# A change to a kernel

A Trainium2 kernel in Tile. Each change is traced through the code before it is run; then its result is given, and at the end why.

## The inputs

From the reference program:

~~~python
D_MODEL = 1024
BATCH = 1
SEQ = 512
DEPTH = 1
HEAD_DIM = 64
GRID_W = 64
NA_HEADS = 8
NA_WIN_ROWS = 8
NA_WIN_COLS = 16
NA_QCOL_BLOCK = 16
NA_KCOL_BLOCK = NA_QCOL_BLOCK + NA_WIN_COLS
DIL_CONFIGS = ((128, 1), (512, 4), (2048, 16))
DIL_HEADS_PER_GROUP = 4
DIL_N_GROUPS = len(DIL_CONFIGS)
DIL_QBLOCK = 64
ROT_DIM = HEAD_DIM // 4
ROPE_THETA = 500000.0
NA_WIDTH = NA_HEADS * HEAD_DIM
DIL_WIDTH = DIL_N_GROUPS * DIL_HEADS_PER_GROUP * HEAD_DIM
DIL_OUT_WIDTH = DIL_HEADS_PER_GROUP * HEAD_DIM
IN_WIDTH = 3 * NA_WIDTH + 3 * DIL_WIDTH + 2 * D_MODEL
PEER_HEADS = 8
PEER_NKEYS = 128
PEER_NEXPERTS = PEER_NKEYS * PEER_NKEYS
PEER_QDIM = 256
PEER_TOPK = 16
PEER_CHUNK = 256
PLE_DIM = 256
RMS_EPS = 1e-6
DEPTH_2 = 2
CHUNK = 64
N_EVEN = (DEPTH_2 + 1) // 2
N_ODD = DEPTH_2 // 2
DIFF_HEADS = 4
DIFF_HEAD_DIM = 64
DIFF_V_DIM = 2 * DIFF_HEAD_DIM
DIFF_WIDTH = DIFF_HEADS * DIFF_V_DIM
Q_BLOCK = 128
POOL_WINDOWS = (2, 4, 8, 16)
POOL_GROUPS = len(POOL_WINDOWS)
def setup_inputs(seed=0):
    out = dict(first_inputs(seed))
    for name, value in second_inputs(seed + 1).items():
        if name != "x":
            out[name + "_2"] = value
    return out
def setup_inputs(seed=0):
    import zlib
    import numpy as np
    out = dict(_drawn_inputs(seed))
    spreads = {}
    factors = {'qk_norm_dil': 2.931,
     'norm_ple': 3.419,
     'norm_final_2': 8.08,
     'ab_lambda_2': 3.387,
     'ab_subln_2': 5.201,
     'gla_b_gk_2': 3.288,
     'gla_norm_2': 27.522,
     'norm_ffn_2': 3.887}
    for name, (base, spread) in spreads.items():
        noise = np.random.default_rng([zlib.crc32(name.encode()), seed]).standard_normal(out[name].shape)
        drawn = base * np.exp(spread * noise) if base else spread * noise
        out[name] = jnp.asarray(drawn.astype(out[name].dtype))
    for name, factor in factors.items():
        out[name] = (out[name] * factor).astype(out[name].dtype)
    return out
~~~

## The kernel

This version passes the check below. Parts that the changes do not touch are left out, as marked.

~~~python
import itertools
import math
from contextlib import ExitStack
import numpy as np
import concourse.bass as bass
import concourse.tile as tile
from concourse import mybir
F32 = mybir.dt.float32
F32R = mybir.dt.float32r
F16 = mybir.dt.float16
I32 = mybir.dt.int32
U32 = mybir.dt.uint32
AF = mybir.ActivationFunctionType
OP = mybir.AluOpType
AX = mybir.AxisListType
PSUM = bass.MemoryType.PSUM
D = 1024
T = 512
EPS = 1e-6
SUMS, SPREAD = 21, 24
NA_TICKS, D_TICKS = (2,), (1, 1, 2)
AB_ORDER = [(w[0], int(w[1])) for w in "q0 k0 q1 k1 q2 k2 q3 k3 v0 v1 v2 v3 u3 u2 u1 u0".split()]
AB_OUT = [(w[0], int(w[1])) for w in "a0 a1 a2 a3 b3 b2 b1 b0".split()]
NEG = -1.0e30
SP = 128
ND = T - SP
class Net:
    def __init__(self, tc, ctx, a, units):
        self.tc, self.nc, self.a = tc, tc.nc, a
        P = lambda name, bufs, **k: ctx.enter_context(tc.tile_pool(name=name, bufs=bufs, **k))
        self.cpool = P("const", 1)
        self.wraw = P("wraw", 4)
        self.wsp = P("wsp", 3)
        self.hp = P("hp", 16)
        self.xp = P("xp", 8)
        self.st = P("st", 8)
        self.ps = P("ps", 1, space=PSUM)
        ctx.enter_context(tc.manual_schedule())
        self.n_names = 0
        self.units = units
        self.loaded = self.hi_to = self.lo_to = self.taken = 0
        self.raw, self.hl = {}, {}
        self.hi_eng, self.lo_eng = "act", "dve"
        self.chains, self.launchers = [], []
        self.n_mm = 6
        self.width = T
        self.mm_done, self.timed, self.pend = 0, [], None
    def nm(self, s="t"):
        self.n_names += 1
        return f"{s}{self.n_names}"
    def psum(self, tag, shape=(128, 512)):
        bufs = {"mm": 2, "s": 2, "pt": 2, "o": 1, "n": 1}[tag]
        return self.ps.tile(list(shape), F32, tag=tag, bufs=bufs, name=self.nm(tag))
    def slot(self, s="t", dt=F32):
        return self.slots.tile([128, 512], dt, tag="slot", name=self.nm(s))
    def pairs(self, n, s):
        return [(self.slot(s, F32R), self.slot(s, F32R)) for _ in range(n)]
    def small(self, n, s="s"):
        return self.st.tile([128, n], F32, tag=f"small{n}", name=self.nm(s))
    def const(self, name, shape, dt=F32):
        return self.cpool.tile(list(shape), dt, tag=name, name=name)
    def load_const(self, name, eng):
        src = self.a[name]
        t = self.const("c_" + name, src.shape)
        eng.dma_start(t, src)
        return t
    def _load(self, eng=None):
        i = self.loaded
        if i < len(self.units):
            t = self.wraw.tile([128, 1024], F32, tag="raw", name=self.nm("raw"))[:, 0:self.units[i].shape[-1]]
            (eng or self.nc.sync).dma_start(t, self.units[i])
            self.raw[i] = t
        self.loaded += 1
    def _hi(self):
        i = self.hi_to
        if i < len(self.units):
            h = self.wsp.tile([128, 1024], F32R, tag="wh", name=self.nm("wh"), bufs=4)[:, 0:self.raw[i].shape[-1]]
            self.round_hi(h, self.raw[i], self.hi_eng)
            self.hl[i] = h
        self.hi_to += 1
    def _lo(self):
        i = self.lo_to
        if i < len(self.units):
            r, h = self.raw.pop(i), self.hl[i]
            l = self.wsp.tile([128, 1024], F32R, tag="wl", name=self.nm("wl"))[:, 0:r.shape[-1]]
            eng = self.nc.gpsimd if self.lo_eng == "pool" else self.nc.vector
            eng.tensor_tensor(l, r, h.bitcast(F32), OP.subtract)
            self.hl[i] = (h, l)
        self.lo_to += 1
    def round_hi(self, h, x, eng="act"):
        if eng == "act":
            self.nc.scalar.activation(h, x, AF.Copy)
        else:
            self.nc.vector.tensor_copy(h, x)
    def take(self):
        i = self.taken
        while self.lo_to <= i + 2:
            while self.hi_to <= self.lo_to:
                self._hi()
            self._lo()
        while self.hi_to <= i + 3:
            self._hi()
        while self.loaded <= i + 6:
            self._load()
        self.taken += 1
        return self.hl.pop(i)
    def later(self, f, n=1):
        def gen():
            yield n
            f()
        self.spawn(gen())
    def hilo(self, x, hi, lo, eng="act", lag=False):
        self.round_hi(hi, x, eng)
        f = lambda: self.nc.vector.tensor_tensor(lo, x, hi.bitcast(F32), OP.subtract)
        self.later(f) if lag else f()
    def act_tile(self):
        return self.hp.tile([128, 1024], F32R, tag="a", name=self.nm("a"))
    def halves(self, t):
        b = t.bitcast(F16)
        return b[:, 0:1024], b[:, 1024:2048]
    def act_tiles(self, n):
        t = [self.act_tile() for _ in range(n)]
        return [(v[:, 0:512], v[:, 512:1024]) for v in t]
    def spawn(self, gen):
        self.chains.append([0, gen])
        self._step(self.chains[-1])
    def _step(self, ch):
        try:
            ch[0] = next(ch[1]) or 1
        except StopIteration:
            ch[0] = None
    def tick(self):
        for ch in list(self.chains) + self.launchers[:1]:
            ch[0] -= 1
            if ch[0] <= 0:
                self._step(ch)
        self.chains = [c for c in self.chains if c[0] is not None]
        self.launchers = [c for c in self.launchers if c[0] is not None]
    def drain(self):
        while self.chains or self.launchers:
            self.tick()
    def wait_for(self, d, i):
        def get():
            while i not in d:
                self.tick()
            return d[i]
        return get
    def launch(self, units, make, ticks):
        def gen():
            for u, n in zip(units, itertools.cycle(ticks)):
                self.spawn(make(u))
                if n:
                    yield n
        self.launchers.append([1, gen()])
    def mm3(self, ps, wh, wl, act, cols):
        K = len(act)
        for k in range(K):
            ah, al = act[k]() if callable(act[k]) else act[k]
            w = cols(wh, k)
            self.nc.tensor.matmul(ps, w, ah, start=(k == 0), stop=False)
            self.nc.tensor.matmul(ps, w, al, start=False, stop=False)
            self.nc.tensor.matmul(ps, cols(wl, k), ah, start=False, stop=(k == K - 1))
            self.counted()
    def counted(self, n=3):
        self.n_mm += n
        self.mm_done += n
        while self.timed and self.timed[0][0] <= self.mm_done:
            self.timed.pop(0)[1]()
        if self.n_mm >= 12:
            self.n_mm -= 12
            self.tick()
    def at(self, n, f):
        self.timed.append((self.mm_done + n, f))
        self.timed.sort(key=lambda e: e[0])
    def linear(self, act, n_tiles, evac):
        K = len(act)
        per = 1024 // (128 * K)
        c = 0
        while c < n_tiles:
            wh, wl = self.take()
            for s in range(min(per, n_tiles - c)):
                ps = self.psum("o" if self.pend == [] else "mm")[:, 0:self.width]
                self.mm3(ps, wh, wl, act,
                         lambda w, k: w[:, (k * per + s) * 128:(k * per + s + 1) * 128])
                if self.pend is None:
                    evac(c, ps)
                else:
                    self.pend.append((evac, c, ps))
                c += 1
    def norm_begin(self, gain):
        self.gain = gain
        self.g_act = self.act_tiles(8)
        self.ss = self.cpool.tile([128, 512], F32, tag="ss", name=self.nm("ss"))
        self.lows = []
# ... lines 195 to 199 left out
        def lo():
            nc.vector.scalar_tensor_tensor(l, x, g, h.bitcast(F32), OP.mult, OP.subtract)
# ... lines 202 to 215 left out
    def norm_sums(self):
        ps = self.psum("n")
        for i in range(4):
            self.nc.tensor.matmul(ps[:, i:i + 1], self.ss[:, i * 128:(i + 1) * 128], self.ones[:, 0:1], start=True, stop=True)
        self.rtok = self.keep(4, "rtok")
        self.rsqrt(self.rtok, ps[:, 0:4], 1.0 / D)
        return self.expand(self.rtok)
    def norm_spread(self, e):
        self.rstd = self.cpool.tile([128, 512], F32, tag="rstd", name=self.nm("rstd"))
        self.nc.scalar.activation(self.rstd, self.spread_ps(e), AF.Copy)
    def norm_start(self, hook=None, sums=SUMS, spread=SPREAD):
        def first():
            e = self.norm_sums()
            self.at(spread, lambda: second(e))
        def second(e):
            self.norm_spread(e)
            pend, self.pend = self.pend, None
            if hook is not None:
                hook()
            for evac, c, ps in pend:
                evac(c, ps)
        self.pend = []
        self.at(sums, first)
    def expand(self, r):
        e = self.slot("sp")
        self.nc.vector.tensor_copy(e.rearrange("p (i n) -> p i n", i=4), r[:, :, None].to_broadcast([128, 4, 128]))
        return e
    def spread_ps(self, e):
        ps = self.psum("n")
        for i in range(4):
            self.nc.tensor.transpose(ps[:, i * 128:(i + 1) * 128], e[:, i * 128:(i + 1) * 128], self.ident)
        return ps
    def rsqrt(self, out, x, scale, eps=EPS):
        self.rsqrt_b(out, *self.rsqrt_a(x, scale, eps))
    def rsqrt_a(self, x, scale, eps=EPS):
        nc = self.nc
        n = x.shape[-1]
        v, y = self.small(n), self.small(n)
        nc.vector.tensor_scalar(v, x, scale, eps, OP.mult, OP.add)
        nc.scalar.activation(y, v, AF.Sqrt)
        return v, y
    def rsqrt_b(self, out, v, y):
        nc = self.nc
        nc.vector.reciprocal(y, y)
        nc.vector.tensor_tensor(v, v, y, OP.mult)
        nc.vector.tensor_tensor(v, v, y, OP.mult)
        nc.vector.tensor_scalar(v, v, -0.5, 1.5, OP.mult, OP.add)
        nc.vector.tensor_tensor(out, y, v, OP.mult)
    def keep(self, n, s):
        return self.cpool.tile([128, n], F32, tag=s, name=self.nm(s))
    def setup(self):
        nc = self.nc
        self.gains = self.load_const("gains", self.nc.sync)
        self.x = [self.xp.tile([128, 512], F32, tag="x", name=self.nm("x")) for c in range(8)]
        io = self.cpool.tile([128, 512], F32, tag="ss", name="io")[:, 0:128]
# ... lines 271 to 281 left out
    def tok_major(self, ps, out=lambda t: t, in_=lambda t: t):
        t = self.slot("t")
        self.nc.scalar.activation(out(t), in_(ps), AF.Copy)
        yield 2
        pt = self.psum("pt")
        for j in range(4):
            self.nc.tensor.transpose(pt[:, j * 128:(j + 1) * 128], t[:, j * 128:(j + 1) * 128], self.ident)
        return pt
    def v_tok(self, ps, r, dst, out=lambda t: t, in_=lambda t: t):
        def chain():
            pt = yield from self.tok_major(ps, out, in_)
            v = dst()
            self.nc.vector.tensor_tensor(v.rearrange("p (i d) -> p i d", i=4), pt.rearrange("p (i d) -> p i d", i=4),
                                         r()[:, :, None].to_broadcast([128, 4, 128]), OP.mult)
        self.spawn(chain())
    def row_sums(self, ps, cols, sq, start=True, stop=True):
        for i in range(4):
            self.nc.tensor.matmul(ps[:, cols[i]:cols[i] + 1], sq[:, i * 128:(i + 1) * 128], self.ones[:, 0:1],
                                  start=start, stop=stop)
    def mix1(self, ctx):
        nc = self.nc
        self.slots = ctx.enter_context(self.tc.tile_pool(name="slot1", bufs=35))
        gp = ctx.enter_context(self.tc.tile_pool(name="gp1", bufs=2))
        slot, pairs = self.slot, self.pairs
        t2x = lambda s: self.xp.tile([128, 512], F32, tag="x", name=self.nm(s))
# ... lines 307 to 317 left out
        def squares():
            s2 = [self.ss, slot("ss2")]
            for c in range(8):
                sq = s2[c] if c < 2 else slot("sq")
                nc.scalar.activation(sq, self.x[c], AF.Square)
                if c >= 2:
                    nc.vector.tensor_tensor(s2[c % 2], s2[c % 2], sq, OP.add)
                if c == 1:
                    yield 1
            nc.vector.tensor_tensor(self.ss, self.ss, s2[1], OP.add)
# ... lines 328 to 333 left out
        def tables():
            yield 8
            R = rope.rearrange("p (o i d) -> p o i d", o=2, i=4)
            G = fg.rearrange("p (g d) -> p g d", g=3)
# ... lines 338 to 352 left out
        O = {"nat": (nat_out, nat_out), "na": (na_out, na_in), "res": (res_out, res_in)}
# ... lines 354 to 374 left out
        def qk_group(n, gi, order, table, dst):
            sums = gp.tile([128, n * 8], F32, tag="sums", name=self.nm("sums"))
            toks = {}
            orders = [order(c) for c in range(n)]
            def first(c, ps):
                pt = yield from self.tok_major(ps, *O[orders[c]])
                sq, x = slot("sq"), slot("xt")
                nc.scalar.activation(x, pt, AF.Copy)
                nc.scalar.activation(sq, pt, AF.Square)
                nc.vector.tensor_reduce(sums[:, c * 8:(c + 1) * 8], sq.rearrange("p (i d) -> p i d", d=64), AX.X, OP.add)
                toks[c] = x
                if c == n - 1:
                    self.spawn(factors())
# ... lines 388 to 403 left out
            def last(c):
# ... lines 405 to 407 left out
                if table is not None:
                    T_ = rt[:, table(c)]
# ... lines 410 to 426 left out
        def v_unit(order, dst):
            return lambda c, ps: self.v_tok(ps, lambda: rtok[order(c)], lambda: dst.setdefault(c, slot("V")), *O[order(c)])
# ... lines 429 to 434 left out
            def evac(c, ps):
                def chain():
                    t = slot("t")
                    out, in_ = O[order]
                    nc.scalar.activation(out(t), in_(ps), AF.Copy)
                    for d, off, n, r in ((dst, 0, 4, order), (dst2, 64, 3, order + "+")):
                        yield 2
                        pt = self.psum("pt")
                        for j in range(n):
                            nc.tensor.transpose(pt[:, j * 128:(j + 1) * 128], t[:, off + j * 128:off + (j + 1) * 128], self.ident)
                        d[c] = slot("V")
                        v3 = lambda x: x[:, 0:n * 128].rearrange("p (i d) -> p i d", i=n)
                        nc.vector.tensor_tensor(v3(d[c]), v3(pt), rtok[r][:, 0:n, None].to_broadcast([128, n, 128]), OP.mult)
                self.spawn(chain())
# ... lines 449 to 454 left out
        def scores(parts, bias, m):
            ps = [self.psum("s") for _ in range(2)]
            n = 256 // len(parts)
            for i, (q, k) in enumerate(parts):
                for hh in range(2):
                    nc.tensor.matmul(ps[hh][:, i * n:(i + 1) * n], q[half(hh)], k[half(hh)], start=True, stop=True)
            s = slot("S")
            for hh in range(2):
                nc.vector.scalar_tensor_tensor(s[:, hh * 256:(hh + 1) * 256], ps[hh][:, 0:256], 0.125, bias[hh], OP.mult, OP.add)
            nc.vector.tensor_reduce(m, s.rearrange("p (h n) -> p h n", h=2), AX.X, OP.max, negate=True)
            return s
        def unit(first, last, ready=lambda u: True):
            def make(u):
# ... lines 468 to 481 left out
                P = slot("PT")
# ... lines 483 to 493 left out
        def accumulate(key, j, parts):
            if key not in acc:
                acc[key] = self.psum("o")
            for i, (v, P) in enumerate(parts):
                for hh in range(2):
                    nc.tensor.matmul(acc[key][half(hh), j * 128:(j + 1) * 128], v[:, half(hh)], P[hh],
                                     start=(i == 0), stop=(i == len(parts) - 1))
            return acc.pop(key) if j == 3 else None
        def window(V, V2, j):
            v, b = (V2, j - 1) if j in (1, 2) else (V, 2 * (j // 3))
            return tile_of(v, b), tile_of(v, b + 1)
        def na_bias(h):
            if h < 8 and h not in bias_t:
                b = slot("bias"), slot("bias")
                nc.sync.dma_start(b[0], self.a["nab"][h][:, 0:512])
                nc.sync.dma_start(b[1][:, 0:256], self.a["nab"][h][:, 512:768])
                bias_t[h] = (b[0][:, 0:256], b[1][:, 0:256], b[1][:, 0:256], b[0][:, 256:512])
        def na_first(u):
            hp, j = u
            for h in range(2 * hp, 2 * hp + 4):
                na_bias(h)
            m = self.small(2)
            s = scores([(tile_of(qn[hp], j), kn[hp][:, k0[j]:k0[j] + 256])], [bias_t[2 * hp + hh][j] for hh in range(2)], m)
            return s, m, self.small(2)
        def na_last(u, P):
            hp, j = u
            o = accumulate(hp, j, list(zip(window(VN[hp], VO[hp], j), P)))
            if o is not None:
                hi, lo = o_na[hp] = self.act_tiles(1)[0]
                v = lambda t: t.rearrange("p (r c) -> p c r", r=8)
                src = o.rearrange("p (c r) -> p c r", r=8)
                nc.scalar.activation(v(hi), src, AF.Copy)
                nc.vector.tensor_tensor(v(lo), src, v(hi.bitcast(F32)), OP.subtract)
        def launch_na():
            while len(kn) < 4:
                yield 1
            self.launch([(hp, j) for hp in range(4) for j in range(4)],
                        unit(na_first, na_last, lambda u: u[0] in VO), NA_TICKS)
        self.spawn(launch_na())
        self.linear(act, 4, v_window(VN, VO, "na"))
        o_kind = {}
        def d_first(u):
            hp, kind, i = u
            if kind == 0:
                parts = [(tile_of(qd[hp], i), kd[hp][:, k0[i]:k0[i] + 256])]
            else:
                parts = [(tile_of(qd[g * 2 + hp], i), tile_of(kd[g * 2 + hp], i)) for g in (1, 2)]
            m = nmax[:, kind, hp, :, i]
            s = scores(parts, [mB if kind else bias_d[i]] * 2, m)
            return s, m, zsum[:, kind, hp, :, i]
        def d_last(u, P):
            hp, kind, i = u
            v = (tile_of(VD[2 + hp], i), tile_of(VD[4 + hp], i)) if kind else window(VD[hp], VDO[hp], i)
            o = accumulate(("d", hp, kind), i, list(zip(v, P)))
            if o is not None:
                t = o_kind[hp, kind] = slot("o")
                if kind == 0:
                    nc.scalar.activation(t, o, AF.Copy)
                else:
                    nc.scalar.activation(t.rearrange("p (m r) -> p r m", r=4), o.rearrange("p (r m) -> p r m", r=4), AF.Copy)
                    self.spawn(merge(hp))
        def merge(hp):
            o0, o1 = o_kind.pop((hp, 0)), o_kind.pop((hp, 1))
            L = stat[:, 80 + 16 * hp:96 + 16 * hp]
# ... lines 558 to 562 left out
            for k in range(2):
                e = slot("e")
                nc.vector.tensor_copy(e.rearrange("p (i h d) -> p i h d", i=4, h=2),
                                      L4[:, k].rearrange("p h i -> p i h")[:, :, :, None].to_broadcast([128, 4, 2, 64]))
                es.append(e)
            nc.gpsimd.tensor_tensor(o0, o0, o1, OP.subtract)
            yield 1
            w = slot("w")
# ... lines 571 to 589 left out
        order = lambda c: "res" if c >= 2 else "nat"
        self.linear(act, 6, qk_group(6, 2, order, lambda c: 0 if c >= 2 else 2, qd))
        self.linear(act, 6, qk_group(6, 3, order, lambda c: 1 if c >= 2 else 3, kd))
        def launch_d():
            while len(kd) < 6:
                yield 1
            self.launch([(hp, k, i) for hp in range(2) for k in range(2) for i in range(4)],
                        unit(d_first, d_last, lambda u: (4 + u[0] in VD if u[1] else u[0] in VDO)), D_TICKS)
        self.spawn(launch_d())
        self.linear(act, 2, v_window(VD, VDO, "nat"))
        self.linear(act, 4, lambda c, ps: v_unit(lambda c: "res", VD)(2 + c, ps))
        gate = {}
        def evac_gate(c, ps):
            g = slot("g")
            nc.vector.tensor_tensor(g, ps, self.rstd, OP.mult)
            nc.scalar.activation(g, g, AF.Tanh, scale=0.5)
            gate[c] = g
        self.linear(act, 16, evac_gate)
        w_na, w_dil = ([self.wait_for(o, i) for i in range(n)] for o, n in ((o_na, 4), (o_dil, 2)))
        mg = []
        def evac_na(c, ps):
            nc.vector.scalar_tensor_tensor(gate[c], gate[c], 1.0, ps, OP.add, OP.mult)
        def evac_dil(c, ps):
            g, g2 = gate[c], gate[c + 8]
            nc.vector.scalar_tensor_tensor(g2, g2, 1.0, ps, OP.add, OP.mult)
            nc.vector.tensor_tensor(g, g, g2, OP.add)
            mg.extend(self.act_tiles(1))
            if c < 7:
                self.hilo(g, *mg[c], lag=True)
            else:
                self.hilo(g, *mg[c], eng="dve")
# ... lines 621 to 629 left out
    def peer(self, ctx):
        nc = self.nc
        fix = ctx.enter_context(self.tc.tile_pool(name="fix2", bufs=1))
        big = ctx.enter_context(self.tc.tile_pool(name="big2", bufs=2))
        dram = ctx.enter_context(self.tc.tile_pool(name="dram2", bufs=1, space=bass.MemoryType.DRAM))
        u_ctx = ExitStack()
        self.slots = u_ctx.enter_context(self.tc.tile_pool(name="slot2", bufs=19))
# ... lines 637 to 639 left out
        fixed = lambda name, n, dt=F32: fix.tile([128, n], dt, tag=name, name=name)
# ... lines 641 to 643 left out
        nc.scalar.dma_start(keys[:, 0:256], self.a["keys"])
        nc.gpsimd.iota(iota2, pattern=[[1, 128], [0, 2]], base=0, channel_multiplier=0, allow_small_or_imprecise_dtypes=True)
        nc.gpsimd.iota(io16, pattern=[[1, 16]], base=0, channel_multiplier=0, allow_small_or_imprecise_dtypes=True)
        hh = []
        def parts(t):
            return t[:, 0:ND], t[:, ND:2 * ND]
        def true_h():
            yield 4
            ts = []
            for c in range(8):
                hh.append(parts(self.act_tile()))
                t = slot("th")
                nc.vector.scalar_tensor_tensor(t, self.x[c], self.gain[:, c:c + 1], self.rstd, OP.mult, OP.mult)
                self.hilo(t[:, SP:], *hh[c], lag=True)
                ts.append(t)
                yield 2
                if c % 4 == 3:
                    pt = self.psum("pt")
                    for j in range(4):
                        nc.tensor.transpose(pt[:, j * 128:(j + 1) * 128], ts[j][:, 0:SP], self.ident)
                    nc.scalar.activation(h_tok[:, (c - 3) * 128:(c + 1) * 128], pt, AF.Copy)
                    ts = []
        VI = [slot("VI") for _ in range(4)]
        U = [v.bitcast(U32) for v in VI]
        v_at = lambda i, half, h: i_at(VI, i, half, h)
        def i_at(t, i, half, h, base=0):
            b = base + half * 128 + h * 16
            return t[i][:, b:b + 16]
        done = []
        def top16(it):
            for v, ix, s, r in it:
                nc.vector.max(v[:, 0:8], s)
            for v, ix, s, r in it:
                nc.vector.max_index(ix[:, 0:8], v[:, 0:8], s)
            for v, ix, s, r in it:
                nc.vector.match_replace(r, v[:, 0:8], s, -3.0e38)
            for v, ix, s, r in it:
                nc.vector.max(v[:, 8:16], r)
            for v, ix, s, r in it:
                nc.vector.max_index(ix[:, 8:16], v[:, 8:16], r)
        def query(c, ps):
            h, half = divmod(c, 2)
            def chain():
                q = slot("q")
                nc.scalar.activation(q, ps, AF.Copy)
                yield 2
                pq = self.psum("pt")
                for i in range(4):
                    nc.tensor.matmul(pq[:, i * 128:(i + 1) * 128], q[:, i * 128:(i + 1) * 128],
                                     keys[:, half * 128:half * 128 + 128], start=True, stop=True)
                sc = slot("sc")
                nc.scalar.activation(sc, pq, AF.Copy)
                yield 1
                s2 = slot("sc2")
                for i0 in (0, 2):
                    it = []
                    for i in (i0, i0 + 1):
                        it.append((i_at(VI, i, half, h), i_at(U, i, half, h, 256), sc[:, i * 128:(i + 1) * 128],
                                   s2[:, i * 128:(i + 1) * 128]))
                    top16(it)
                    if i0 == 0:
                        yield 1
                done.append(c)
            self.spawn(chain())
        sel = {}
        def select(i):
# ... lines 710 to 714 left out
            SC, PO = sp[:, 0:128].rearrange("p (h s) -> p h s", h=8), sp.bitcast(U32)[:, 128:256].rearrange("p (h s) -> p h s", h=8)
# ... lines 716 to 736 left out
            P = sp.bitcast(I32)[:, 128:256]
# ... lines 738 to 759 left out
            for half in range(2):
                tab = fi[:, half * 128:(half + 1) * 128].rearrange("p (h a) -> p h a", h=8)
                for hp in range(4):
# ... lines 763 to 766 left out
                    e4 = e.rearrange("p (h s a) -> p h s a", h=2, s=16)
                    nc.gpsimd.tensor_tensor(e4, e4, tab[:, 2 * hp:2 * hp + 2, None, :].to_broadcast([128, 2, 16, 16]), OP.mult)
                    todo.append((half, hp, e3))
                    if len(todo) > 2:
                        hf, h2, e_ = todo.pop(0)
                        nc.vector.tensor_reduce(idx[:, hf * 128 + h2 * 32:hf * 128 + h2 * 32 + 32], e_, AX.X, OP.add)
# ... lines 773 to 780 left out
            pt = self.psum("pt")
            for k, t in enumerate((idx[:, 0:128], idx[:, 128:256], g)):
                nc.tensor.transpose(pt[:, k * 128:(k + 1) * 128], t, self.ident)
            o = slot("idxT").bitcast(F16)
            nc.scalar.activation(o[:, 0:256], pt[:, 0:256], AF.Copy)
            nc.scalar.activation(o[:, 256:384], pt[:, 256:384], AF.Copy, scale=2.0 ** 14)
            nc.vector.scalar_tensor_tensor(o[:, 384:512], pt[:, 256:384], 2.0 ** 14, o[:, 256:384], OP.mult, OP.subtract)
            sel[i] = o
        TB = 24
        Gd = dram.tile([ND // TB, 128, 128, TB], F32, name="Gd")
        ad = dram.tile([128, 128, ND], F32, name="ad")
        def g_products(st, t0, o1, parts, block):
            yield 1
            for b in range(2):
                pg = self.psum("s")
                for k in range(4):
                    for n, r in enumerate(parts):
                        nc.tensor.matmul(pg[:, k * 128:(k + 1) * 128], o1[:, 2 * b + k // 2, :, k % 2], r[:, 2 * b + k // 2, :, k % 2],
                                         start=(n == 0), stop=(n == 1))
                nc.scalar.activation(st[:, :, t0 + 4 * b:t0 + 4 * b + 4].rearrange("p i t -> p t i"),
                                     pg.rearrange("p (t i) -> p t i", t=4), AF.Copy, scale=2.0 ** -14)
                yield 1
            if block is not None:
                nc.scalar.dma_start(Gd[block], st)
        st = {}
        def build_g(i):
            o = sel.pop(i)
            it = iota2.rearrange("p (i t) -> p i t", t=2)[:, None].to_broadcast([128, 4, 128, 2])
            for t in range(0, 128, 8):
                block, t0 = divmod((i - 1) * 128 + t, TB)
                if t0 == 0:
                    st[block] = big.tile([128, 128, TB], F32, tag="big", name=self.nm("st"))
                room = [v for _ in range(2) for v in self.halves(self.act_tile())]
                o1, r1, r2, o2 = (v.rearrange("p (b i t) -> p b i t", b=4, t=2) for v in room)
                col = lambda j: o[:, j * 128 + t:j * 128 + t + 8].rearrange("p (b t) -> p b t", b=4)[
                    :, :, None, :].to_broadcast([128, 4, 128, 2])
                nc.vector.tensor_tensor(o1, it, col(0), OP.is_equal)
                nc.vector.tensor_tensor(o2, it, col(1), OP.is_equal)
                yield 2
                for j, r in enumerate((r1, r2)):
                    nc.vector.tensor_tensor(r, o2, col(2 + j), OP.mult)
                self.spawn(g_products(st[block], t0, o1, (r1, r2), block if t0 == TB - 8 else None))
                yield 1 + (t // 8) % 2
        self.pace = 3
        def routing():
            while len(done) < 16:
                yield 1
            yield from select(0)
            self.spawn(fetched())
            yield from select(1)
            for i in range(1, 4):
                nxt = select(i + 1) if i < 3 else None
                for n, w in enumerate(build_g(i)):
                    if nxt is not None and n % 2 == 0:
                        if next(nxt, "end") == "end":
                            nxt = None
                    yield w
                if nxt is not None:
                    yield from nxt
            yield 3
            self.pace = 1
            yield from load_g(0)
            yield 2
            self.spawn(prepare(0))
            yield from load_g(1)
        gather = {"tile": lambda: self.hp.tile([128, D], F32, tag="a", name=self.nm("row"))}
        y_done = []
        PACES = itertools.cycle((2, 2, 1, 2, 1))
        def fetched():
            jobs = [(m, k) for m in "uv" for k in range(128)]
            rows = {}
            def fetch(n):
                if n < len(jobs):
                    m, k = jobs[n]
                    rows[n] = gather["tile"]()
                    nc.gpsimd.indirect_dma_start(rows[n], None, self.a["rows_" + m],
                                                 bass.IndirectOffsetOnAxis(ap=at[:, k:k + 1], axis=0))
            for n in range(3):
                fetch(n)
            for n, (m, k) in enumerate(jobs):
                yield self.pace or next(PACES)
                r = rows.pop(n)
                if m == "u":
                    nc.vector.scalar_tensor_tensor(r, r, 1.0, h_tok, OP.mult, OP.mult, accum_out=a_tok[:, k:k + 1])
                elif k == 0:
                    nc.vector.tensor_scalar(y_tok, r, w_tok[:, 0:1], None, OP.mult)
                else:
                    nc.vector.scalar_tensor_tensor(y_tok, r, w_tok[:, k:k + 1], y_tok, OP.mult, OP.add)
                fetch(n + 3)
                if m == "u" and k % 32 == 31:
                    b = slice(k - 31, k + 1)
                    nc.scalar.activation(a_tok[:, b], a_tok[:, b], AF.Gelu)
                    nc.vector.tensor_tensor(w_tok[:, b], w_tok[:, b], a_tok[:, b], OP.mult)
            for b in range(2):
                yield 1
                pt = self.psum("pt")
                for j in range(4):
                    c = 4 * b + j
                    nc.tensor.transpose(pt[:, j * 128:(j + 1) * 128], y_tok[:, c * 128:(c + 1) * 128], self.ident)
                for j in range(4):
                    x = self.x[4 * b + j][:, 0:SP]
                    nc.vector.tensor_tensor(x, pt[:, j * 128:(j + 1) * 128], x, OP.add)
            y_done.append(1)
        self.norm_start(lambda: self.spawn(true_h()))
        self.linear(act, 16, query)
        while len(hh) < 8:
            self.tick()
        C, G, ready = {}, {}, {g: 0 for g in range(16)}
        def load_g(g):
            G[g] = big.tile([128, ND // TB, 8 * TB], F32, tag="big", name=self.nm("G"))
            for q in range(0, ND // TB, 4):
                nc.sync.dma_start(G[g][:, q:q + 4, :].rearrange("p b (i t) -> p b i t", t=TB),
                                  Gd[q:q + 4, :, g * 8:(g + 1) * 8, :].rearrange("b p i t -> p b i t"))
                yield 2
        def prepare(g):
            if g:
                C[g] = [parts(self.act_tile()) for _ in range(8)]
            else:
                C[g] = [tuple(v[:, 0:ND] for v in p) for p in pairs(8, "C")]
            gt = G.pop(g)
            src = {}
            def fetch(k):
                if k < 8:
                    src[k] = self.slot("ar")[:, 0:ND]
                    nc.sync.dma_start(src[k], ad[g * 8 + k])
            def split(k, a):
                self.round_hi(C[g][k][0], a)
                yield 1
                nc.vector.tensor_tensor(C[g][k][1], a, C[g][k][0].bitcast(F32), OP.subtract)
                ready[g] += 1
            def split_later(k, a):
                yield 1
                yield from split(k, a)
            fetch(0)
            fetch(1)
            for k in range(8):
                fetch(k + 2)
                yield 2 if k % 3 else 1
                a = src.pop(k)
                v = a.rearrange("p (b t) -> p b t", t=TB)
                nc.gpsimd.tensor_tensor(v, v, gt[:, :, k * TB:(k + 1) * TB], OP.mult)
                self.spawn(split_later(k, a))
        self.spawn(routing())
        self.width = ND
        def gelu(c, ps):
            a = slot("a")[:, 0:ND]
            nc.scalar.activation(a, ps, AF.Gelu)
            nc.scalar.dma_start(ad[c], a)
        def until(f):
            while not f():
                self.tick()
        for c in range(128):
            self.linear(hh, 1, lambda _, ps, c=c: gelu(c, ps))
        self.pace = None
        for g in range(16):
            last = g == 15
            until(lambda: ready[g] == 8)
            if g == 1:
                u_ctx.close()
                self.slots = ctx.enter_context(self.tc.tile_pool(name="slot3", bufs=7))
                rows = ctx.enter_context(self.tc.tile_pool(name="rows3", bufs=6))
                wide = lambda dt=F32: rows.tile([128, D], dt, tag="row", name=self.nm("row"))
                gather["tile"] = wide
            def evac(c, ps):
                x = self.x[c][:, SP:]
                nc.vector.tensor_tensor(x, ps, x, OP.add)
                if last:
                    if c == 0:
                        self.norm_begin(self.gains[:, 16:24])
                    self.norm_chunk(c)
            if not last:
                self.spawn(prepare(g + 1))
                if g < 14:
                    self.spawn(load_g(g + 2))
            else:
                until(lambda: y_done)
                pp = []
                for k in range(2):
                    p = h_tok[:, k * 512:(k + 1) * 512]
                    nc.scalar.dma_start(p, self.a["p"][k])
                    t = wide(F32R)
                    pp.append((t[:, 0:512], t[:, 512:1024]))
                    self.hilo(p, *pp[k])
            for c in range(8):
                self.linear_one(C[g], c, evac)
            C.pop(g)
        self.width = T
        t = [y_tok, h_tok, wide(), wide()]
        self.ple(pp, [v[:, k * 512:(k + 1) * 512] for v in t for k in range(2)])
    def linear_one(self, act, c, evac):
        self.linear(act, 1, lambda _, ps: evac(c, ps))
    def peer_units(self):
        a = self.a
        return [a[n][i] for n, k in (("peer_w_query", 16), ("peer_u", 128), ("peer_v", 128)) for i in range(k)]
    def ple(self, pp, pw):
        nc = self.nc
        slot = self.slot
        act = self.g_act
        def evac_p(c, ps):
            nc.scalar.activation(pw[c], ps, AF.Copy)
        self.at(SUMS, lambda: self.at(SPREAD, lambda e=self.norm_sums(): self.norm_spread(e)))
        self.linear(pp, 8, evac_p)
        def evac(c, ps):
            t, x = slot("t"), self.x[c]
            nc.vector.tensor_tensor(t, ps, self.rstd, OP.mult)
            nc.scalar.activation(t, t, AF.Tanh, scale=0.5)
            nc.vector.scalar_tensor_tensor(t, t, 1.0, pw[c], OP.add, OP.mult)
            nc.vector.scalar_tensor_tensor(x, t, 0.5, x, OP.mult, OP.add)
            if c == 0:
                self.norm_begin(self.gains[:, 24:32])
            self.norm_chunk(c)
        self.linear(act, 8, evac)
    def mix2(self, ctx):
        nc = self.nc
        self.slots = ctx.enter_context(self.tc.tile_pool(name="slot4", bufs=36))
# ... lines 996 to 999 left out
        for dst, name in ((lamv, "lambda"), (mdiag, "mdiag"), (sub, "subln"), (psc, "pool_scale"), (inv, "inv")):
            nc.gpsimd.dma_start(dst, self.a[name])
        pw = slot("pw")
        nc.gpsimd.dma_start(pw, self.a["pool_w"])
        lt = slot("lt")
        nlam = self.keep(1, "nlam")
        def lam():
            l4 = lamv.rearrange("p (k d) -> p k d", k=4)
            nc.vector.tensor_tensor(lt[:, 0:128].rearrange("p (k d) -> p k d", k=2), l4[:, 0:4:2], l4[:, 1:4:2], OP.mult)
            e = self.small(2)
            nc.vector.tensor_reduce(e, lt[:, 0:128].rearrange("p (k d) -> p k d", k=2), AX.X, OP.add)
            nc.scalar.activation(e, e, AF.Exp)
            nc.vector.tensor_tensor(nlam, e[:, 1:2], e[:, 0:1], OP.subtract)
            nc.vector.tensor_scalar(nlam, nlam, -0.2, None, OP.add)
        q, k, V, acc = {}, {}, {}, {}
        out_a, out_b = {}, {}
        def scaled(dst, c, ps):
            t = slot("qk")
            if dst is q:
                nc.vector.scalar_tensor_tensor(t, ps, 0.125, self.rstd, OP.mult, OP.mult)
            else:
                nc.vector.tensor_tensor(t, ps, self.rstd, OP.mult)
            dst[c] = t
        def pool(g, ps):
# ... lines 1024 to 1026 left out
            def chain():
                s, sh = u, 1
                while sh < w:
                    yield 1
                    n = slot("ws")
                    nc.gpsimd.tensor_copy(n[:, 0:sh], s[:, 0:sh])
                    nc.gpsimd.tensor_tensor(n[:, sh:512], s[:, sh:512], s[:, 0:512 - sh], OP.add)
                    s, sh = n, sh * 2
                yield 1
# ... lines 1036 to 1045 left out
                nc.vector.scalar_tensor_tensor(l, p2, psc[:, g:g + 1], h.bitcast(F32), OP.mult, OP.subtract)
            self.spawn(chain())
        def attend(u):
            h, i = u
            n = (i + 1) * 128
            S, z = [], []
            for m in range(2):
# ... lines 1053 to 1059 left out
                nc.scalar.activation(s[:, :n], ps[:, :n], AF.Exp, bias=mx, accum_out=zz)
                S.append(s[:, :n])
                z.append(zz)
            yield 1
            nc.vector.reciprocal(z[1], z[1])
# ... lines 1065 to 1072 left out
            PT = slot("PT")
            nc.scalar.activation(PT[:, :n], pt[:, :n], AF.Copy)
            yield 1
            while h not in V:
                yield 1
            if h not in acc:
                acc[h] = self.psum("o")
            for j in range(i + 1):
# ... lines 1081 to 1084 left out
            o, sq = slot("o"), slot("sq")
            src = acc.pop(h)
            nc.scalar.activation(sq, src, AF.Square)
            nc.scalar.activation(o, src, AF.Copy)
            yield 1
            pn = self.psum("n")
# ... lines 1091 to 1099 left out
        def attention():
            for h in range(4):
                while h not in k:
                    yield 1
                for i in range(4):
                    self.spawn(attend((h, i)))
                    yield 1
        self.norm_start()
        self.spawn(attention())
        v_unit = lambda c, ps: self.v_tok(ps, lambda: self.rtok, lambda: V.setdefault(c, slot("V")))
# ... lines 1110 to 1116 left out
    def gla_early(self):
        nc = self.nc
        w = self.slot("wk")
        nc.gpsimd.dma_start(w[:, 0:128], self.a["w_gk"])
        self.wk = self.const("wk", (128, 256), F32R)
        def split():
            yield 20
            x = w[:, 0:128].rearrange("p (k n) -> p k n", n=16)
            v = self.wk.rearrange("p (k w n) -> p w k n", w=2, n=16)
            nc.scalar.activation(v[:, 0], x, AF.Copy)
            nc.vector.tensor_tensor(v[:, 1], x, v[:, 0].bitcast(F32), OP.subtract)
        self.spawn(split())
    def ffn(self, ctx, gain, name, out=None):
        nc = self.nc
        self.slots = ctx.enter_context(self.tc.tile_pool(name=name, bufs=36))
        slot = self.slot
        act = self.g_act
        hid = {}
        def up(g):
            hid[g] = self.act_tiles(8) if g % 2 == 0 else self.pairs(8, "hid")
            def evac(c, ps):
                t = slot("t")
                nc.vector.scalar_tensor_tensor(t, ps, 0.0, self.rstd, OP.max, OP.mult)
                nc.scalar.activation(t, t, AF.Square)
                if c < 7:
                    self.hilo(t, *hid[g][c], lag=True)
                else:
                    self.hilo(t, *hid[g][c])
            self.linear(act, 8, evac)
        def down(g):
            if g == 3:
                self.residual(hid[g], gain, last=gain is None)
            else:
                self.linear(hid[g], 8, lambda c, ps: nc.vector.tensor_tensor(self.x[c], ps, self.x[c], OP.add))
            del hid[g]
# ... lines 1152 to 1164 left out
    def ffn_units(self, i):
        w1, w2 = self.a[f"ffn_w1_{i}"], self.a[f"ffn_w2_{i}"]
        up = lambda g: [w1[g * 8 + c] for c in range(8)]
        down = lambda g: [w2[g * 8 + c] for c in range(8)]
        return up(0) + up(1) + down(0) + up(2) + down(1) + up(3) + down(2) + down(3)
    def gla(self, ctx):
        nc = self.nc
        self.slots = ctx.enter_context(self.tc.tile_pool(name="slot6", bufs=37))
# ... lines 1173 to 1175 left out
        up, b_gk, gn = c1[0:32, 0:512], self.keep(4, "b_gk"), self.keep(8, "gn")
# ... lines 1177 to 1189 left out
        ps = self.psum("o")
# ... lines 1191 to 1196 left out
        def evac_low(_, ps):
            nc.vector.tensor_tensor(low[0:32], ps[0:32], self.rstd[0:32], OP.mult)
            self.spawn(decay())
# ... lines 1200 to 1220 left out
        def head(h):
# ... lines 1222 to 1258 left out
            for t in range(9):
                yield 1
                for l, step in ((t - 3, 3), (t - 2, 2), (t - 1, 1), (t, 0)):
                    if not 0 <= l < 6:
                        continue
                    L = 32 >> l
# ... lines 1265 to 1342 left out
            def chain():
                yield 1
                nc.vector.scalar_tensor_tensor(g, th, 1.0, g, OP.add, OP.mult)
                while c // 2 not in oo:
                    yield 1
                nc.vector.tensor_tensor(g, g, oo[c // 2][c % 2], OP.mult)
                o = self.act_tiles(1)[0]
                self.round_hi(o[0], g)
                yield 1
                nc.vector.tensor_tensor(o[1], g, o[0].bitcast(F32), OP.subtract)
                out[c] = o
            self.spawn(chain())
        def scaled(dst, h, ps, f):
            t = slot("qk")
            if f is None:
                nc.vector.tensor_tensor(t, ps, self.rstd, OP.mult)
            else:
                nc.vector.scalar_tensor_tensor(t, ps, f, self.rstd, OP.mult, OP.mult)
            dst[h] = t
# ... lines 1362 to 1366 left out
        def new_v(c):
            if c % 2 == 0:
                vt[c // 2] = self.hp.tile([128, 1024], F32, tag="a", name=self.nm("V"))
            V[c] = vt[c // 2][:, (c % 2) * 512:(c % 2) * 512 + 512]
            return V[c]
# ... lines 1372 to 1375 left out
    def final_chunk(self, c):
        nc = self.nc
        if c == 0:
            self.xg = {}
            self.ss = self.cpool.tile([128, 512], F32, tag="ss", name=self.nm("ss"))
# ... lines 1381 to 1393 left out
        ps = self.psum("n")
# ... lines 1395 to 1412 left out
    def load_x(self):
        self.x = [self.xp.tile([128, 512], F32, tag="x", name=self.nm("x")) for c in range(8)]
        for c in range(8):
            self.nc.sync.dma_start(self.x[c], self.a["x"][c])
    def residual(self, act, gain, scale=None, last=False):
        nc = self.nc
        def evac(c, ps):
            x = self.x[c]
            if scale is None:
                nc.vector.tensor_tensor(x, ps, x, OP.add)
            else:
                nc.vector.scalar_tensor_tensor(x, ps, scale, x, OP.mult, OP.add)
            if last:
                self.final_chunk(c)
            else:
                if c == 0:
                    self.norm_begin(gain)
                self.norm_chunk(c)
        self.linear(act, 8, evac)
def w_units(w):
    K, N = w.shape
    n = 1024 // (K // 128)
    return np.ascontiguousarray(w.reshape(K // 128, 128, N // n, n).transpose(2, 1, 0, 3).reshape(N // n, 128, 1024))
def cols8(g):
    return g.reshape(-1, 128).T
def host(i):
# ... lines 1439 to 1450 left out
    o["qkg"] = np.stack([np.tile(v, 2) for v in (n[0], n[1], np.where(rot, f(1), d[0]), np.where(rot, f(1), d[1]))], 1)
    o["fg"] = np.tile(np.concatenate([d[0, :16], d[1, :16], d[1, :16]])[None], (128, 1))
# ... lines 1453 to 1487 left out
    o["lambda"] = np.tile(i["ab_lambda_2"][0].reshape(1, 256), (128, 1))
# ... lines 1489 to 1492 left out
    o["inv"] = np.tile((f(1) / np.arange(1, 17, dtype=f))[None], (128, 1))
# ... lines 1494 to 1506 left out
    for l in range(6):
        L = 32 >> l
# ... lines 1509 to 1526 left out
def kernel(**inputs):
# ... lines 1528 to 1532 left out
    for n, v in arrays.items():
        feeds[f"in_{n}_dram"] = v
        aps[n] = nc.dram_tensor(f"in_{n}_dram", v.shape, mybir.dt.from_np(v.dtype), kind="ExternalInput").ap()
    out = nc.dram_tensor("out_0_dram", (8, 128, T), F32, kind="ExternalOutput").ap()
# ... lines 1537 to 1541 left out
~~~

## The check

Each version is built for the chip and then run in the instruction-level simulator with its race detector on. The run must end, and the outputs must be finite and agree with the reference within bounds. A version can fail by a data race, a semaphore race, a deadlock, NaN or inf, wrong values, a read of memory that it has not written, or a refusal by the build. The simulator fills memory that was never written with NaN and refuses most reads of bytes that still belong to an earlier tile. Tile gives a tile its slot at its first write; tiles of one tag take their slots in the order in which the code first writes them, while other ready work may be reordered; a deadlock over slots is found when the kernel is built.

## Change 1, to the kernel above

~~~diff
--- before.py
+++ after.py
@@ -24,6 +24,7 @@
 NEG = -1.0e30
 SP = 128
 ND = T - SP
+LEAD = 6
 class Net:
     def __init__(self, tc, ctx, a, units):
         self.tc, self.nc, self.a = tc, tc.nc, a
@@ -656,7 +657,7 @@
                 nc.vector.scalar_tensor_tensor(t, self.x[c], self.gain[:, c:c + 1], self.rstd, OP.mult, OP.mult)
                 self.hilo(t[:, SP:], *hh[c], lag=True)
                 ts.append(t)
-                yield 2
+                yield 1
                 if c % 4 == 3:
                     pt = self.psum("pt")
                     for j in range(4):
@@ -787,7 +788,7 @@
             nc.vector.scalar_tensor_tensor(o[:, 384:512], pt[:, 256:384], 2.0 ** 14, o[:, 256:384], OP.mult, OP.subtract)
             sel[i] = o
         TB = 24
-        Gd = dram.tile([ND // TB, 128, 128, TB], F32, name="Gd")
+        Gd = dram.tile([16, 128, ND // TB, 8 * TB], F32, name="Gd")
         ad = dram.tile([128, 128, ND], F32, name="ad")
         def g_products(st, t0, o1, parts, block):
             yield 1
@@ -801,7 +802,7 @@
                                      pg.rearrange("p (t i) -> p t i", t=4), AF.Copy, scale=2.0 ** -14)
                 yield 1
             if block is not None:
-                nc.scalar.dma_start(Gd[block], st)
+                nc.scalar.dma_start(Gd[:, :, block, :].rearrange("g p n -> p g n"), st.rearrange("p (g i) t -> p g (i t)", g=16))
         st = {}
         def build_g(i):
             o = sel.pop(i)
@@ -834,6 +835,8 @@
                     if nxt is not None and n % 2 == 0:
                         if next(nxt, "end") == "end":
                             nxt = None
+                    if i == 2 and nxt is None:
+                        self.pace = 2
                     yield w
                 if nxt is not None:
                     yield from nxt
@@ -845,7 +848,10 @@
             yield from load_g(1)
         gather = {"tile": lambda: self.hp.tile([128, D], F32, tag="a", name=self.nm("row"))}
         y_done = []
-        PACES = itertools.cycle((2, 2, 1, 2, 1))
+        left = []
+        def spread(jobs, ticks):
+            for n in range(jobs):
+                yield (n + 1) * ticks // jobs - n * ticks // jobs
         def fetched():
             jobs = [(m, k) for m in "uv" for k in range(128)]
             rows = {}
@@ -858,7 +864,9 @@
             for n in range(3):
                 fetch(n)
             for n, (m, k) in enumerate(jobs):
-                yield self.pace or next(PACES)
+                if self.pace is None and not left:
+                    left.append(spread(len(jobs) - n, 228))
+                yield next(left[0], 1) if left else self.pace
                 r = rows.pop(n)
                 if m == "u":
                     nc.vector.scalar_tensor_tensor(r, r, 1.0, h_tok, OP.mult, OP.mult, accum_out=a_tok[:, k:k + 1])
@@ -881,16 +889,11 @@
                     x = self.x[4 * b + j][:, 0:SP]
                     nc.vector.tensor_tensor(x, pt[:, j * 128:(j + 1) * 128], x, OP.add)
             y_done.append(1)
-        self.norm_start(lambda: self.spawn(true_h()))
-        self.linear(act, 16, query)
-        while len(hh) < 8:
-            self.tick()
         C, G, ready = {}, {}, {g: 0 for g in range(16)}
         def load_g(g):
             G[g] = big.tile([128, ND // TB, 8 * TB], F32, tag="big", name=self.nm("G"))
-            for q in range(0, ND // TB, 4):
-                nc.sync.dma_start(G[g][:, q:q + 4, :].rearrange("p b (i t) -> p b i t", t=TB),
-                                  Gd[q:q + 4, :, g * 8:(g + 1) * 8, :].rearrange("b p i t -> p b i t"))
+            for q in range(0, 128, 32):
+                nc.scalar.dma_start(G[g][q:q + 32], Gd[g, q:q + 32])
                 yield 2
         def prepare(g):
             if g:
@@ -902,7 +905,7 @@
             def fetch(k):
                 if k < 8:
                     src[k] = self.slot("ar")[:, 0:ND]
-                    nc.sync.dma_start(src[k], ad[g * 8 + k])
+                    (nc.scalar if g > 1 else nc.sync).dma_start(src[k], ad[g * 8 + k])
             def split(k, a):
                 self.round_hi(C[g][k][0], a)
                 yield 1
@@ -918,10 +921,9 @@
                 yield 2 if k % 3 else 1
                 a = src.pop(k)
                 v = a.rearrange("p (b t) -> p b t", t=TB)
-                nc.gpsimd.tensor_tensor(v, v, gt[:, :, k * TB:(k + 1) * TB], OP.mult)
+                nc.vector.tensor_tensor(v, v, gt[:, :, k * TB:(k + 1) * TB], OP.mult)
                 self.spawn(split_later(k, a))
         self.spawn(routing())
-        self.width = ND
         def gelu(c, ps):
             a = slot("a")[:, 0:ND]
             nc.scalar.activation(a, ps, AF.Gelu)
@@ -929,8 +931,19 @@
         def until(f):
             while not f():
                 self.tick()
-        for c in range(128):
-            self.linear(hh, 1, lambda _, ps, c=c: gelu(c, ps))
+        def up(c):
+            self.width = ND
+            self.linear(hh, 1, lambda _, ps: gelu(c, ps))
+            self.width = T
+        self.norm_start(lambda: self.spawn(true_h()))
+        for c in range(16):
+            self.linear(act, 1, lambda _, ps: query(c, ps))
+            if c >= LEAD:
+                until(lambda: len(hh) == 8)
+                up(c - LEAD)
+        for c in range(16 - LEAD, 128):
+            up(c)
+        self.width = ND
         self.pace = None
         for g in range(16):
             last = g == 15
@@ -971,7 +984,10 @@
         self.linear(act, 1, lambda _, ps: evac(c, ps))
     def peer_units(self):
         a = self.a
-        return [a[n][i] for n, k in (("peer_w_query", 16), ("peer_u", 128), ("peer_v", 128)) for i in range(k)]
+        q, u, v = ([a[n][i] for i in range(k)] for n, k in (("peer_w_query", 16), ("peer_u", 128), ("peer_v", 128)))
+        for c in range(LEAD, 16):
+            q.insert(2 * c - LEAD + 1, u[c - LEAD])
+        return q + u[16 - LEAD:] + v
     def ple(self, pp, pw):
         nc = self.nc
         slot = self.slot
~~~

### Trace

1. The diff, hunk by hunk.
 - `LEAD = 6` is a new module constant.
 - `true_h`: `yield 2` becomes `yield 1` (tags "a", "slot", "pt").
 - `Gd` becomes `[16, 128, ND // TB, 8 * TB]` = [16,128,16,192] in DRAM.
 - The `g_products` store goes to `Gd[:, :, block, :]` with `st` regrouped.
 - `routing` sets `self.pace = 2` late in i == 2.
 - `PACES` is replaced by `left` and `spread`, used in `fetched`.
 - The old query block (`norm_start`, `linear(act, 16, query)`, wait on `hh`) is removed here.
 - `load_g` loads by 32 partitions on the scalar queue.
 - `prepare` fetches on the scalar queue for g > 1, and its product moves from gpsimd to vector.
 - The early `self.width = ND` is removed. `up(c)`, a one-unit query loop and interleaved up products are added.
 - `peer_units` interleaves the weight units.

2. Weight order. `q.insert(2 * c - LEAD + 1, u[c - LEAD])`: c=6 inserts u0 at 7, after q0..q6. c=7 inserts u1 at 9, after q7. c=15 inserts u9 at 25, after q15. The list is then 26 long, followed by `u[16 - LEAD:]` = u10 onward. The loop takes q0..q5, then q6,u0, q7,u1, up to q15,u9, then `up(10)`..`up(127)`. The orders agree, and `take()` indexes by the same count.

3. Gd layout. ND = 384 and TB = 24 give 16 blocks. `st` is [128,128,24], and `p (g i) t -> p g (i t)` with g=16 gives [128,16,192]. The destination slice `Gd[:, :, block, :]` as `p g n` is [128,16,192]. The load `Gd[g, q:q + 32]` is [32,16,192] into `G[g][q:q + 32]`, a [32,16,192] slice, and q = 0, 32, 64, 96 covers all partitions. Column `k*TB + t` of G is i = 8g+k, which matches `gt[:, :, k * TB:(k + 1) * TB]`. Partition is dim 0 in each SBUF view. Shapes and meaning close.

4. Product on vector. Both inputs are SBUF F32 tiles starting at partition 0, [128,16,24] each, written in place at the same addresses. The Trainium skill's VectorE page warns about two SBUF inputs starting in different quadrants. Here both start in quadrant 0, so the line `nc.vector.tensor_tensor(v, v, gt[...], OP.mult)` is legal.

5. `true_h` with `yield 1`. Question: is a lo half read before it is written? The step for c=7 appends to `hh`, writes hi, and spawns lo one tick later. `until(lambda: len(hh) == 8)` returns after that tick. `up(0)` reaches k = 7 after 21 counted matmuls, and `if self.n_mm >= 12` ticks at least once within 12 of them, so the lo of chunk 7 is written in code order before the k = 7 product. The lo of chunk 6 was spawned a tick earlier and runs in the tick of c=7. This closes.

6. The width. Queries run at T and ups at ND: `up` sets `self.width = ND` and restores T. The final `self.width = ND` precedes the v loop, which needs 384 columns. The pended tile is allocated at c = 0 with T. That agrees with `pq`'s four 128-column products over `q`.

7. The query loop and the pending mechanism.
 - `norm_start` sets `self.pend = []` and does `self.at(21, first)`. `first` schedules `second` at a further 24.
 - Let mm_done be M at `norm_start`. `first` is due at M+21 and `second` at M+45.
 - With K = 8, `per` = 1024//(128*8) = 1, so one `linear(act, 1, ...)` call issues 8*3 = 24 matmuls.
 - Trip c = 0: `self.pend == []`, so the PSUM tile has tag "o". `first` fires at M+21, and the call ends at M+24 with `pend` still a list. `self.pend.append((evac, c, ps))` stores the lambda.
 - Trip c = 1: the matmuls run from M+24 to M+48. `second` fires at M+45, and runs `for evac, c, ps in pend: evac(c, ps)`.

8. Which query does that stored lambda run? The new line is `self.linear(act, 1, lambda _, ps: query(c, ps))`. It discards the index passed to it and reads `c` from the enclosing `peer`. No default binds it, unlike the removed `lambda _, ps, c=c: gelu(c, ps)`. The `c` local to `linear` and the one local to `second` are other variables.
 - At M+45 the loop variable in `peer` is already 1, so the stored lambda calls `query(1, ps)` with the projection of unit 0.
 - After the matmuls of trip 1, `self.pend is None` holds, and the lambda of trip 1 calls `query(1, ps)` again.
 - Trips 2..15 evacuate at once, each with its own c. `query(0, ...)` is never called.
 - In the old code `linear(act, 16, query)` stored `query` itself with its own c = 0, so the deferred call was right.

9. Are `gelu` calls touched by the same thing? `up(c)` has `c` as its parameter, and by then `pend` is None, so each `gelu` sees its own c. Only the first query is affected.

10. What is left unwritten? `query(0)` has h = 0, half = 0 and would write `i_at(VI, i, 0, 0)` = `VI[i][:, 0:16]` and `i_at(U, i, 0, 0, 256)` = columns 256:272, for i = 0..3. Query 1 writes columns 128:144 and 384:400, twice. Queries 2..15 write the other heads. The printed lines hold no memset of `VI`: `VI = [slot("VI") for _ in range(4)]` only allocates. So those 16 value and 16 index columns are written by nothing.

11. Does the wait stop it? `while len(done) < 16` counts entries. `done` receives 1 twice and 2..15 once each, which makes 16 entries, so routing goes on to `select(0)` and there is no hang at this place.

12. Does `select` read those columns? Lines 710 to 714, 716 to 736 and 738 to 759 are left out, so the exact reads are not seen. `v_at` is the printed accessor for head h and half, and `select` handles all eight heads and both halves (`h=8`, `for half in range(2)`, `tab` covering `fi[:, half * 128:...]`). The top-16 of head 0, half 0 has no other source than those columns. The slots lie in pool "slot2", opened after mix1's "slot1" pool. The bytes are either never written or left by earlier tiles, and the simulator refuses or flags the read.

13. Remaining places. `spread` may yield 0, and `ch[0] = next(ch[1]) or 1` turns it into 1. `left` is filled once, when `self.pace` is None, and before that `self.pace` is 3, 2 or 1, so `next(left[0], 1)` never runs on an empty list. The scalar queue now carries the Gd stores, the G loads and the `ad` loads for g > 1. The Trainium skill's DMA page says one queue does not order dependent DMAs, but `Gd` and `ad` are pool tiles whose accesses Tile orders by semaphore.

14. Forecast. The late-bound `c` is certain on every schedule, because `second` is fixed at matmul 45, inside trip 1. It leaves `VI[i][:, 0:16]` and its index columns unwritten, and the first `select` needs them. NaN or wrong routing would only come later, if the read itself were let through. The version should fail by a read of memory that was not written under `VI`.

Verdict before the run: it reads memory that it has not written, or goes out of bounds (chance of passing: 4 in 100).

### Result

The version read memory that it had not written, or went out of bounds.

~~~text
RuntimeError: Attempt to read data for sbuf tensor VI814_3911 (id: 593) accessed memory that's potentially conflicting with
  - S655_2987 (line 56, 
~~~

## Trying a fix

Steps 8 and 10 found this fault. The message's `VI814_3911` is one of the `VI` tiles whose first 16 columns `query(0)` should write; `S655_2987` is the earlier tile whose bytes they still hold. The message is cut after "line 56". The query lambda must bind its own `c`.

~~~diff
--- before.py
+++ after.py
@@ -938,5 +938,5 @@
         self.norm_start(lambda: self.spawn(true_h()))
         for c in range(16):
-            self.linear(act, 1, lambda _, ps: query(c, ps))
+            self.linear(act, 1, lambda _, ps, c=c: query(c, ps))
             if c >= LEAD:
                 until(lambda: len(hh) == 8)
~~~

The default `c=c` keeps 0 in the stored lambda, so the call made during trip 1 runs `query(0, ps)` and each of the 16 queries runs once. `linear` passes only two arguments, so the default stands. `up` already has its own `c`. The patch adds no tile. What remains is a wrong order of `Gd` accesses that the early stop hid; the shapes and weight order closed, so this weighs little. Chance of passing: 87 in 100.

The patched version passed the check.

The pass confirms that the default `c=c` cures the fault. It adds no ordering and gives up no part of the change. The wrong `Gd` order that the forecast left open did not appear. The other hunks passed together, and none is proven alone; the patched version was not run on a chip. The printed lines show no second place to mend.

## Why change 1 failed

The rule that decides the case is Python's late binding: a lambda looks up a variable of the enclosing function when it is called, unless a default binds it at definition. The refusal rule is the check's. Before the change, `linear` stored `query` together with its own index. A chip would compute wrongly too (not run): head 0's first half would be selected from leftover bytes.

The trace in hindsight. The forecast was right, and the pass of the patched version bears out its cause. Step 8 decided it, and steps 10 and 11 carry it to unwritten columns and a wait that still opens; these steps hold. Step 12 rested on left-out lines of `select`; the message settles that `VI` is read while its bytes conflict with an earlier `S` tile, though the reading instruction is not printed.

To carry over. When a Python loop makes callbacks that read its loop variable, as when one call over a range is split into a loop of calls, check whether any callback can be deferred past its trip, and if so whether it keeps its own value of that variable, through a default or through the parameter of a helper such as `up(c)`.
